# Gate projection of the mLSTM block recast as weight-stationary matmuls, with bias on ScalarE, a PE turn back to token rows, and scratch moved into HEAD and YC

A Trainium2 kernel in raw Bass, reviewed for correctness before it was run.

## The reference

~~~python
import jax, jax.numpy as jnp
from jax import lax
import numpy as np
D_MODEL = 2048
BATCH = 1
SEQ = 256
DEPTH = 2
MLSTM_WIDTH = D_MODEL
MLSTM_HEADS = 4
MLSTM_HEAD_DIM = MLSTM_WIDTH // MLSTM_HEADS
CHUNK = 128
QK_CONV = 5
FGATE_BIAS_LO = 3.0
FGATE_BIAS_HI = 6.0
CONV_WIDTH = D_MODEL
CONV_KERNEL = 31
EPS = 1e-6
_SIZES = (MLSTM_WIDTH,) * 5 + (4 * MLSTM_HEADS,) + (CONV_WIDTH,) * 3 + (D_MODEL,) * 2
N_IN = int(sum(_SIZES))
_OFFSETS = tuple(int(o) for o in np.cumsum(_SIZES)[:-1])
GATE_OFFSET = 5 * MLSTM_WIDTH
kernel_name = "bidir_mlstm_conformer_conv_gated_hybrid"
def rms_norm(x, w):
    xf = x.astype(jnp.float32)
    y = xf * lax.rsqrt(jnp.mean(xf * xf, axis=-1, keepdims=True) + EPS)
    return (y * w.astype(jnp.float32)).astype(x.dtype)
def layer_norm(x, w, b):
    xf = x.astype(jnp.float32)
    mu = jnp.mean(xf, axis=-1, keepdims=True)
    var = jnp.mean(jnp.square(xf - mu), axis=-1, keepdims=True)
    y = (xf - mu) * lax.rsqrt(var + EPS)
    return (y * w.astype(jnp.float32) + b.astype(jnp.float32)).astype(x.dtype)
def depthwise_conv(x, w):
    K = w.shape[0]
    return lax.conv_general_dilated(
        x, w[:, None, :].astype(x.dtype), window_strides=(1,),
        padding=[(K // 2, K // 2)],
        dimension_numbers=("NWC", "WIO", "NWC"),
        feature_group_count=x.shape[-1])
def mlstm_chunkwise(q, k, v, log_i, log_f):
    N, H, S, dh = q.shape
    nc = S // CHUNK
    def to_chunks(t):
        t = t.reshape((N, H, nc, CHUNK) + t.shape[3:])
        return jnp.moveaxis(t, 2, 0)
    xs = tuple(to_chunks(t) for t in (q, k, v, log_i, log_f))
    causal_in_chunk = jnp.tril(jnp.ones((CHUNK, CHUNK), dtype=bool))
    def step(carry, inp):
        C, n, m = carry
        qj, kj, vj, ij, fj = inp
        g = jnp.cumsum(fj, axis=-1)
        a = g + m[..., None]
        D = g[..., :, None] - g[..., None, :] + ij[..., None, :]
        D = jnp.where(causal_in_chunk, D, -jnp.inf)
        m_row = jnp.maximum(a, jnp.max(D, axis=-1))
        w_intra = jnp.exp(D - m_row[..., None])
        w_inter = jnp.exp(a - m_row)
        s = jnp.einsum("nhld,nhsd->nhls", qj, kj) * w_intra
        num = (jnp.einsum("nhls,nhse->nhle", s, vj)
               + w_inter[..., None] * jnp.einsum("nhld,nhde->nhle", qj, C))
        den = jnp.sum(s, axis=-1) + w_inter * jnp.einsum("nhld,nhd->nhl", qj, n)
        h = num / jnp.maximum(jnp.abs(den), jnp.exp(-m_row))[..., None]
        G = g[..., -1]
        b = G[..., None] - g + ij
        m_new = jnp.maximum(G + m, jnp.max(b, axis=-1))
        wk = jnp.exp(b - m_new[..., None])[..., None] * kj
        decay = jnp.exp(G + m - m_new)
        C_new = decay[..., None, None] * C + jnp.einsum("nhsd,nhse->nhde", wk, vj)
        n_new = decay[..., None] * n + jnp.sum(wk, axis=2)
        return (C_new, n_new, m_new), h
    init = (jnp.zeros((N, H, dh, dh), jnp.float32),
            jnp.zeros((N, H, dh), jnp.float32),
            jnp.zeros((N, H), jnp.float32))
    _, hs = lax.scan(step, init, xs)
    return jnp.moveaxis(hs, 0, 2).reshape(N, H, S, dh)
def hybrid_layer(x, norm_w, w_in, b_in, qk_conv_w, mlstm_norm_w, w_a,
                 dw_w, dw_b, ln_w, ln_b, w_b, w_out):
    B, S, _ = x.shape
    H, dh = MLSTM_HEADS, MLSTM_HEAD_DIM
    f32 = jnp.float32
    hn = rms_norm(x, norm_w)
    u = jnp.einsum("bsd,dn->bsn", hn, w_in) + b_in
    q, k, v, o, z_a, gates, glu_a, glu_b, z_b, g_a, g_b = jnp.split(u, _OFFSETS, axis=-1)
    qk = jax.nn.silu(depthwise_conv(jnp.concatenate([q, k], axis=-1), qk_conv_w))
    q, k = jnp.split(qk, 2, axis=-1)
    def heads(t):
        return t.reshape(B, S, H, dh).transpose(0, 2, 1, 3).astype(f32)
    qh, kh, vh = heads(q), heads(k) * (dh ** -0.5), heads(v)
    gates = gates.astype(f32).reshape(B, S, 4, H).transpose(2, 0, 3, 1)
    i_fw, f_fw, i_bw, f_bw = gates[0], gates[1], gates[2], gates[3]
    flip = lambda t: jnp.flip(t, axis=2)
    both = lambda fw, bw: jnp.concatenate([fw, flip(bw)], axis=0)
    h2 = mlstm_chunkwise(both(qh, qh), both(kh, kh), both(vh, vh),
                         both(i_fw, i_bw), jax.nn.log_sigmoid(both(f_fw, f_bw)))
    ht = h2[:B] + flip(h2[B:])
    ht = jax.nn.sigmoid(heads(o)) * ht
    ht = ht * lax.rsqrt(jnp.mean(ht * ht, axis=-1, keepdims=True) + EPS)
    ya = ht.transpose(0, 2, 1, 3).reshape(B, S, MLSTM_WIDTH) * mlstm_norm_w.astype(f32)
    ya = ya.astype(x.dtype) * jax.nn.silu(z_a)
    y_a = jnp.einsum("bsw,wd->bsd", ya, w_a)
    c = glu_a * jax.nn.sigmoid(glu_b)
    c = depthwise_conv(c, dw_w) + dw_b
    c = jax.nn.silu(layer_norm(c, ln_w, ln_b)) * jax.nn.silu(z_b)
    y_b = jnp.einsum("bsw,wd->bsd", c, w_b)
    merged = jax.nn.sigmoid(g_a) * y_a + jax.nn.sigmoid(g_b) * y_b
    return x + jnp.einsum("bsd,de->bse", merged, w_out)
def setup_inputs(seed: int = 0) -> dict:
    key = jax.random.key(seed)
    ks = jax.random.split(key, 16)
    f32 = jnp.float32
    L, D, H = DEPTH, D_MODEL, MLSTM_HEADS
    nrm = lambda k, shape, scale: scale * jax.random.normal(k, shape, f32)
    x = nrm(ks[0], (BATCH, SEQ, D), 1.0)
    norm_w = 1.0 + nrm(ks[1], (L, D), 0.02)
    w_in = nrm(ks[2], (L, D, N_IN), D ** -0.5)
    b_in = nrm(ks[3], (L, N_IN), 0.02)
    f_bias = jnp.linspace(FGATE_BIAS_LO, FGATE_BIAS_HI, H, dtype=f32)
    b_in = b_in.at[:, GATE_OFFSET + H:GATE_OFFSET + 2 * H].add(f_bias)
    b_in = b_in.at[:, GATE_OFFSET + 3 * H:GATE_OFFSET + 4 * H].add(f_bias)
    qk_conv_w = nrm(ks[4], (L, QK_CONV, 2 * MLSTM_WIDTH), QK_CONV ** -0.5)
    mlstm_norm_w = 1.0 + nrm(ks[5], (L, MLSTM_WIDTH), 0.02)
    w_a = nrm(ks[6], (L, MLSTM_WIDTH, D), MLSTM_WIDTH ** -0.5)
    dw_w = nrm(ks[7], (L, CONV_KERNEL, CONV_WIDTH), CONV_KERNEL ** -0.5)
    dw_b = nrm(ks[8], (L, CONV_WIDTH), 0.02)
    ln_w = 1.0 + nrm(ks[9], (L, CONV_WIDTH), 0.02)
    ln_b = nrm(ks[10], (L, CONV_WIDTH), 0.02)
    w_b = nrm(ks[11], (L, CONV_WIDTH, D), CONV_WIDTH ** -0.5)
    w_out = nrm(ks[12], (L, D, D), D ** -0.5)
    final_norm_w = 1.0 + nrm(ks[13], (D,), 0.02)
    return {"x": x, "norm_w": norm_w, "w_in": w_in, "b_in": b_in,
            "qk_conv_w": qk_conv_w, "mlstm_norm_w": mlstm_norm_w, "w_a": w_a,
            "dw_w": dw_w, "dw_b": dw_b, "ln_w": ln_w, "ln_b": ln_b, "w_b": w_b,
            "w_out": w_out, "final_norm_w": final_norm_w}
def reference(x, norm_w, w_in, b_in, qk_conv_w, mlstm_norm_w, w_a, dw_w, dw_b,
              ln_w, ln_b, w_b, w_out, final_norm_w):
    for l in range(DEPTH):
        x = hybrid_layer(x, norm_w[l], w_in[l], b_in[l], qk_conv_w[l], mlstm_norm_w[l],
                         w_a[l], dw_w[l], dw_b[l], ln_w[l], ln_b[l], w_b[l], w_out[l])
    return rms_norm(x, final_norm_w)
_drawn_inputs = setup_inputs
def setup_inputs(seed=0):
    import zlib
    import numpy as np
    out = dict(_drawn_inputs(seed))
    spreads = {}
    factors = {'norm_w': 3.038,
     'mlstm_norm_w': 6.278,
     'dw_b': 5.337,
     'ln_w': 8.0,
     'ln_b': 8.0,
     'final_norm_w': 2.778}
    for name, (base, spread) in spreads.items():
        noise = np.random.default_rng([zlib.crc32(name.encode()), seed]).standard_normal(out[name].shape)
        drawn = base * np.exp(spread * noise) if base else spread * noise
        out[name] = __import__('jax').numpy.asarray(drawn.astype(out[name].dtype))
    for name, factor in factors.items():
        out[name] = (out[name] * factor).astype(out[name].dtype)
    return out
~~~

## The kernel before

This version passed the check below.

Parts that the change does not touch are left out, as marked.

~~~python
from contextlib import ExitStack
import concourse.bass as bass
from concourse import mybir
F32 = mybir.dt.float32
F32R = mybir.dt.float32r
ALU = mybir.AluOpType
ACT = mybir.ActivationFunctionType
ds = bass.ds
P = 128
L = 2
D = 2048
S = 256
ST = S // P
KT = D // P
H = 4
HT = KT // H
DH = D // H
QK_TAPS = 5
DW_TAPS = 31
PAD = DW_TAPS // 2
CW = S + PAD
EPS = 1e-6
NG = 4 * H
GATE0 = 5 * D
GLU_A, GLU_B, Z_B, G_A, G_B = (GATE0 + NG + i * D for i in range(5))
EXP_CAP = 88.0
QC = 4
KQ = KT // QC
PC = 2 * P
N_GLU, N_HEAD, N_GA, N_ZB, N_GB, N_OUT = KT, 10 * H, KT, KT // 2, KT, KT // 2
AT_GLU = 0
AT_HEAD = AT_GLU + N_GLU
AT_GA = AT_HEAD + N_HEAD
AT_ZB = AT_GA + N_GA
AT_GB = AT_ZB + N_ZB
AT_OUT = AT_GB + N_GB
NP = AT_OUT + N_OUT
NORM_W = 0
B_MAIN, B_CONV = KT, 6 * KT
QK_W = 11 * KT
DW_W = QK_W + QK_TAPS * 2 * KT
MNORM_W, DW_B, LN_W, LN_B = (DW_W + (DW_TAPS + i) * KT for i in range(4))
PARS = LN_B + KT
PBLK = PARS // P
assert PBLK * P == PARS
Q_T, K_T, V_T, O_T, Z_T = (i * KT for i in range(5))
Y_SPLIT = 10
HEAD_STEPS = 108
LAYER_STEPS = 740
class Steps:
    def __init__(self, eng, sem):
        self.eng, self.sem, self.base, self.k, self.outer = eng, sem, 0, 0, []
    def mark(self, instruction):
        instruction.then_inc(self.sem, 1)
        self.k += 1
    def wait(self, back=0):
        self.eng.wait_ge(self.sem, self.base + (self.k - back))
    def enter(self, index, per):
        self.outer.append((self.base, self.k, per))
        self.base, self.k = self.eng.snap(self.base + index * per + self.k), 0
    def leave(self, rounds):
# ... lines 62 to 64 left out
def build_trunk(nc, x, norm_w, w_in, b_in, qk_conv_w, mlstm_norm_w, w_a, dw_w, dw_b,
                ln_w, ln_b, w_b, w_out, final_norm_w, out):
    with ExitStack() as ctx:
        def sb(name, shape, dt=F32):
            return ctx.enter_context(nc.sbuf_tensor(name, shape, dt))
        def sem(name):
            return ctx.enter_context(nc.semaphore(name))
        X = sb("X", [P, KT, S])
        Hs = sb("Hs", [P, KT, 2 * S], F32R)
        YC = sb("YC", [P, KT, 2 * S], F32R)
        CP = sb("CP", [P, KT * CW + PAD])
        M = sb("M", [P, KT, S])
        HEAD = sb("HEAD", [P, KT, S])
        QB = sb("QB", [P, HT, S])
        EW = sb("EW", [P, HT, S])
        QPAD = sb("QPAD", [P, 2, S + QK_TAPS - 1])
        T = sb("T", [P, 2, 2, S])
        ROWS = sb("ROWS", [2 * H, 2, S])
        ACC = sb("ACC", [P, 2, S])
        CWT = sb("CWT", [P, 2, DW_TAPS + 1])
        RR = sb("RR", [P, S])
        RAW = sb("RAW", [P, QC, KQ, PC])
        W = sb("W", [P, QC, 2, KQ, PC], F32R)
        PAR = sb("PAR", [P, L * PARS + KT])
        IDENT = sb("IDENT", [P, P])
        ONES = sb("ONES", [P, P])
        GBIAS = sb("GBIAS", [P, L, NG])
        GLOW = sb("GLOW", [P, ST, NG])
        GC = sb("GC", [P, ST, 4, 2 * H])
        CCOL = sb("CCOL", [P, ST, 2 * H])
        ECOL = sb("ECOL", [P, 2, H, ST])
        R4 = sb("R4", [P, 2 * ST])[:]
        EPSC = sb("EPSC", [P, 1])
        WH, WL = W[:, :, 0, :, :], W[:, :, 1, :, :]
        K_, V_, SO_ = (HEAD[:, HT * i:HT * (i + 1), :] for i in (0, 2, 3))
        VS = V_.rearrange("p (s a) b -> p s (a b)", s=ST)
        VB = HEAD[:, HT:HT + 2, :].rearrange("p a b -> p (a b)")
        KV_ = K_
        GW = HEAD[:, 2 * HT, :].rearrange("p (k g) -> p k g", k=KT)
        GS = YC[:, 0, :].rearrange("p (k g) -> p k g", k=KT)
        F_R, A_R, I_R, G_R, C_R, CB_R, Z_R, N_R = (HEAD[0:2 * H, i, :] for i in range(8))
        RS = EW[0:2 * H, 0:2, :]
        XROWS = M[:, :, :].rearrange("p (s a) b -> p s (a b)", s=ST)
        SQUARES = HEAD[:, :, :].rearrange("p (s a) b -> p s (a b)", s=ST)
        PROWS = CP[:, 0:(L * PBLK + 1) * P].rearrange("p (b c) -> p b c", c=P)
        ps = ctx.enter_context(nc.psum_tensor("ps", [P, 4, 2 * S], F32))
        px = ctx.enter_context(nc.psum_tensor("px", [P, 4, 2 * S], F32))
        x_rows_in = [sem(f"x_rows_in{i}") for i in range(2)]
        rows_in = sem("rows_in")
        raw_in = [sem(f"raw_in{c}") for c in range(QC)]
        gate_in = sem("gate_in")
        hi_made = sem("hi_made")
        lo_made = sem("lo_made")
        multiplied = sem("multiplied")
        low_out = sem("low_out")
        pairs_out = sem("pairs_out")
        ident_made, ones_made, pads_made = sem("ident_made"), sem("ones_made"), sem("pads_made")
        rows_turned = sem("rows_turned")
        par_first, par_made = sem("par_first"), sem("par_made")
        x_turned = sem("x_turned")
        x_in = sem("x_in")
        x_summed = sem("x_summed")
        x_total = sem("x_total")
        squared = sem("squared")
        sq_added = sem("sq_added")
        summed = sem("summed")
        rms_made, inv_spread = sem("rms_made"), sem("inv_spread")
        h_made, h_hi, h_lo = sem("h_made"), sem("h_hi"), sem("h_lo")
        gw_hi, gw_lo = sem("gw_hi"), sem("gw_lo")
        gates_mm, gates_low = sem("gates_mm"), sem("gates_low")
        gcols_made, grows_mm = sem("gcols_made"), sem("grows_mm")
        f_abs, f_exp, f_log = sem("f_abs"), sem("f_exp"), sem("f_log")
        m_made, rows_made, ccol_mm = sem("m_made"), sem("rows_made"), sem("ccol_mm")
        glu_sig = sem("glu_sig")
        qk_summed, qk_silu = sem("qk_summed"), sem("qk_silu")
        rs_made = sem("rs_made")
        scores, m_spread, e_spread = sem("scores"), sem("m_spread"), sem("e_spread")
        e_ready, exp_made, masked = sem("e_ready"), sem("exp_made"), sem("masked")
        heads_seen = sem("heads_seen")
        pw_made, pw_summed = sem("pw_made"), sem("pw_summed")
        dens, dens_inv, dens_spread = sem("dens"), sem("dens_inv"), sem("dens_spread")
        a_made = sem("a_made")
        v_bias_in = sem("v_bias_in")
# ... lines 148 to 169 left out
        out_v = out.rearrange("b (s p) d -> p (b s) d", p=P)
        row_loads = []
        def param_rows(row, src):
            n, done = src.shape[1], 0
            while done < n:
                at = row + done
                k = min(n - done, P - at % P)
                row_loads.append((PROWS[at % P:at % P + k, ds(at // P, L, PBLK), :],
                                  src[:, done:done + k, :].rearrange("l t c -> t l c")))
                done += k
        for column, vector in ((NORM_W, norm_w), (B_MAIN, b_in[:, 0:GATE0]),
                               (B_CONV, b_in[:, GATE0 + NG:]), (MNORM_W, mlstm_norm_w),
                               (DW_B, dw_b), (LN_W, ln_w), (LN_B, ln_b)):
            param_rows(column, vector.rearrange("l (t c) -> l t c", c=P))
        param_rows(QK_W, qk_conv_w.rearrange("l k (t c) -> l (k t) c", c=P))
        param_rows(DW_W, dw_w.rearrange("l k (t c) -> l (k t) c", c=P))
        row_loads += [(PROWS[0:KT, L * PBLK, :], final_norm_w.rearrange("(t c) -> t c", c=P)),
                      (GBIAS[:], b_in[:, GATE0:GATE0 + NG].partition_broadcast(P))]
        def par(l, column, count=1, step=1):
            return PAR[:, ds(l * PARS + column, count, step)]
        def conv_in(tile, tap):
            return CP[:, ds(tile * CW + tap, S)]
        def conv_out(tile, count):
            return CP[:, tile * CW:(tile + count) * CW].rearrange(
                "p (t c) -> p t c", c=CW)[:, :, PAD:CW]
        def spread(rows, count):
            return rows.unsqueeze(1).to_broadcast([P, count, S])
        def buf(g):
            return (EW, QB)[g % 2]
        def duo_buf(p):
            return buf(p // 2)[:, 2 * (p % 2):2 * (p % 2) + 2, :]
        block = ctx.enter_context(nc.Block())
        @block.sync
        def _(sp):
            for i in range(2):
                cols = slice(i * D // 2, (i + 1) * D // 2)
                sp.dma_start(XROWS[:, :, cols], x.rearrange("b (s p) d -> p (b s) d", p=P)[:, :, cols]
                             ).then_inc(x_rows_in[i], 16)
            for dst, src in row_loads:
                sp.dma_start(dst, src).then_inc(rows_in, 16)
            def load_pair(w, l, col, n):
                for c in range(QC):
                    sp.wait_ge(lo_made, n * QC + (c + 1))
                    sp.dma_start(RAW[:, c, :, :], w[l, :, c * KQ:(c + 1) * KQ, ds(col, PC)]
                                 ).then_inc(raw_in[c], 16)
            with sp.Fori(0, L) as l:
                load_pair(w_in_v, l, GLU_A, sp.snap(l * NP))
                sp.wait_ge(cb_lo, l * H + 1)
                sp.dma_start(GW, w_in_v[l, :, :, GATE0:GATE0 + NG]).then_inc(gate_in, 16)
                load_pair(w_in_v, l, GLU_B, sp.snap(l * NP + 1))
                with sp.Fori(1, N_GLU // 2) as j:
                    n = sp.snap(l * NP + AT_GLU + j * 2)
                    load_pair(w_in_v, l, j * PC + GLU_A, n)
                    load_pair(w_in_v, l, j * PC + GLU_B, n + 1)
                with sp.Fori(0, H) as h:
                    n = sp.snap(l * NP + AT_HEAD + h * 10)
                    sp.wait_ge(v_made, l * H + h + 1)
                    sp.dma_start(VB, b_in[ds(l, 1), ds(h * DH + V_T * P, DH)].partition_broadcast(P)
                                 ).then_inc(v_bias_in, 16)
                    for i, first in enumerate((K_T, Q_T, V_T, O_T, Z_T)):
                        load_pair(w_in_v, l, h * DH + first * P, n + 2 * i)
                        load_pair(w_in_v, l, h * DH + (first * P + PC), n + (2 * i + 1))
                with sp.Fori(0, N_GA // 2) as j:
                    n = sp.snap(l * NP + AT_GA + j * 2)
                    load_pair(w_in_v, l, j * PC + G_A, n)
                    load_pair(w_a_v, l, j * PC, n + 1)
                with sp.Fori(0, N_ZB) as j:
                    load_pair(w_in_v, l, j * PC + Z_B, sp.snap(l * NP + AT_ZB + j))
                with sp.Fori(0, N_GB // 2) as j:
                    n = sp.snap(l * NP + AT_GB + j * 2)
                    load_pair(w_in_v, l, j * PC + G_B, n)
                    load_pair(w_b_v, l, j * PC, n + 1)
                with sp.Fori(0, N_OUT) as j:
                    load_pair(w_out_v, l, j * PC, sp.snap(l * NP + AT_OUT + j))
            for i in range(2):
                for s in range(ST):
                    sp.wait_ge(y_rows[s], i + 1)
                    cols = slice(i * D // 2, (i + 1) * D // 2)
                    sp.dma_start(out_v[:, s, cols], XROWS[:, s, cols]).then_inc(stored, 16)
            sp.wait_ge(stored, 2 * 16 * ST)
        @block.gpsimd
        def _(pool):
            steps = Steps(pool, pool_steps)
            steps.mark(nc.gpsimd.memset(IDENT[:], 0.0))
            steps.wait()
            nc.gpsimd.affine_select(out=IDENT[:], in_=IDENT[:], compare_op=ALU.not_equal, fill=1.0,
                                    base=0, pattern=[[-1, P]], channel_multiplier=1
                                    ).then_inc(ident_made, 1)
            steps.mark(nc.gpsimd.memset(GC[:], 0.0))
            steps.mark(nc.gpsimd.memset(QPAD[:], 0.0))
            pool.wait_ge(rows_turned, 1)
            steps.mark(nc.gpsimd.memset(CP[:, 0:KT * CW].rearrange("p (t c) -> p t c", c=CW)
                                        [:, :, 0:PAD], 0.0))
            steps.mark(nc.gpsimd.memset(CP[:, KT * CW:], 0.0))
            steps.wait()
            pool.sem_inc(pads_made, 1)
            with pool.Fori(0, L) as l:
                n0 = pool.snap(l * NP)
                for c in range(QC):
                    pool.wait_ge(hi_made, n0 * QC + (c + 1))
                    nc.gpsimd.tensor_tensor(out=WL[:, c, :, :], in0=RAW[:, c, :, :],
                                            in1=WH[:, c, :, :].bitcast(F32), op=ALU.subtract
                                            ).then_inc(lo_made, 1)
                with pool.Fori(0, H) as h:
# ... lines 274 to 276 left out
                    for d in range(2):
                        sign = 1 - 2 * d
                        w = EW[:, 2 * d:2 * d + 2, :]
                        nc.gpsimd.affine_select(out=w, in_=w, compare_op=ALU.is_ge, fill=0.0,
                                                base=0, pattern=[[-P * sign, ST], [sign, S]],
                                                channel_multiplier=-sign).then_inc(masked, 1)
                    pool.wait_ge(v_bias_in, u * 16 + 16)
                    pool.wait_ge(pairs_out, l * NP + h * 10 + (AT_HEAD + 8))
                    nc.gpsimd.tensor_tensor(out=VS, in0=VS,
                                            in1=VB.unsqueeze(1).to_broadcast([P, ST, DH]),
                                            op=ALU.add).then_inc(v_made, 1)
        @block.scalar
        def _(act):
            def split_hi(n, c):
                act.wait_ge(raw_in[c], n * 16 + 16)
                act.wait_ge(multiplied, n * QC + (c + 1))
                nc.scalar.copy(WH[:, c, :, :], RAW[:, c, :, :]).then_inc(hi_made, 1)
            def low_half(n, k, bias=None):
                act.wait_ge(multiplied, n * QC + (k + 2) * QC)
                act.wait_ge(pairs_out, n + (k + 1))
# ... lines 297 to 305 left out
            def split_rest(n, k, first=1, last=QC):
                for c in range(first, last):
                    split_hi(n + (k + 1), c)
            def split_and_low(n, k, bias=None):
                split_rest(n, k, 0)
                low_half(n, k, bias)
# ... lines 312 to 330 left out
            act.wait_ge(x_turned, 2)
            nc.scalar.copy(X[:, KT // 2:KT, :], px[:].rearrange("p a (b c) -> p (a b) c", c=S)
                           ).then_inc(x_in, 1)
            act.wait_ge(par_first, 1)
            nc.scalar.copy(PAR[:, P:], ps[:].rearrange("p a b -> p (a b)")[:, P:L * PARS + KT]
                           ).then_inc(par_made, 1)
            def sigmoid_out(n, k, where, done):
                act.wait_ge(pairs_out, n + (k + 3))
                nc.scalar.activation(where, where, ACT.Sigmoid).then_inc(done, 1)
            with act.Fori(0, L) as l:
                n0 = act.snap(l * NP)
                split_hi(n0, 0)
                for p in range(KT // 2):
                    act.wait_ge(h_made, l * (KT // 2) + (p + 1))
                    nc.scalar.copy(Hs[:, 2 * p:2 * p + 2, 0:S], duo_buf(p)).then_inc(h_hi, 1)
                    if p in (0, 2, 4):
                        split_hi(n0, p // 2 + 1)
                act.wait_ge(gate_in, l * 16 + 16)
                nc.scalar.copy(GS[:, :, 0:NG], GW).then_inc(gw_hi, 1)
                def glu_bias(j, half):
                    return lambda t: par(l, j * 2 + (B_CONV + KT * half + t))
                split_and_low(n0, 0, glu_bias(0, 0))
                split_rest(n0, 1, 0, 1)
                act.wait_ge(gates_mm, l + 1)
                nc.scalar.copy(GLOW[:], px[:, 0:ST, NG:2 * NG]).then_inc(gates_low, 1)
                split_rest(n0, 1)
                low_half(n0, 1, glu_bias(0, 1))
                sigmoid_out(n0, 1, QB[:, 2:4, :], glu_sig)
                split_rest(n0, 2, 0, 1)
                act.wait_ge(grows_mm, l + 1)
                nc.scalar.activation(A_R, px[0:2 * H, 2, S:2 * S], ACT.Abs)
                nc.scalar.copy(I_R, px[0:2 * H, 2, 0:S]).then_inc(f_abs, 1)
                act.wait_ge(f_abs, l + 1)
                nc.scalar.activation(A_R, A_R, ACT.Exp, scale=-1.0).then_inc(f_exp, 1)
                act.wait_ge(f_exp, l + 1)
                nc.scalar.activation(A_R, A_R, ACT.Ln, bias=1.0).then_inc(f_log, 1)
                split_rest(n0, 2)
                low_half(n0, 2, glu_bias(1, 0))
# ... lines 369 to 381 left out
                with act.Fori(0, H) as h:
                    n = act.snap(l * NP + AT_HEAD + h * 10)
                    u = act.snap(l * H + h)
                    def bias(first):
                        return lambda t: par(l, h * HT + (B_MAIN + first + t))
                    split_rest(n, 0)
# ... lines 388 to 424 left out
                    act.wait_ge(ya_made, u + 1)
                    nc.scalar.copy(YC[:, ds(h * HT, HT), 0:S], KV_).then_inc(ya_hi, 1)
                with act.Fori(0, N_GA // 2) as j:
                    n = act.snap(l * NP + AT_GA + j * 2)
# ... lines 429 to 453 left out
                def cb_high(g):
                    act.wait_ge(cb_made, l * 4 + (g + 1))
                    nc.scalar.copy(YC[:, 4 * g:4 * g + 4, 0:S], buf(g)[:]).then_inc(cb_hi, 1)
                split_rest(n, 0)
                low_half(n, 0, zb_bias(0))
# ... lines 459 to 509 left out
                act.wait_ge(m_sum, l * (N_GB // 2) + (N_GB // 2 + 1))
                nc.scalar.copy(Hs[:, 12:16, 0:S], M[:, 12:16, :]).then_inc(m_hi, 1)
                split_hi(n + 2, 3)
                def out_duo(n, k, d):
# ... lines 514 to 532 left out
            for i in range(2):
                act.wait_ge(y_turned, 2 * i + 2)
                cols = slice(i * D // 2, (i + 1) * D // 2)
                nc.scalar.activation(XROWS[:, 1, cols], ps[:].rearrange("p a b -> p (a b)")[:, cols],
                                     ACT.Identity, scale=R4[:, 1:2]).then_inc(y_rows[1], 1)
        @block.vector
        def _(dve):
            steps = Steps(dve, dve_steps)
            v = nc.vector
            def split_lo(n, c):
                dve.wait_ge(hi_made, n * QC + (c + 1))
                v.tensor_tensor(WL[:, c, :, :], RAW[:, c, :, :], WH[:, c, :, :].bitcast(F32),
                                ALU.subtract).then_inc(lo_made, 1)
            def pair_out(n, k, dst):
                dve.wait_ge(low_out, n + (k + 1))
# ... lines 548 to 559 left out
            steps.mark(v.tensor_copy(X[:, 0:KT // 2, :],
                                     ps[:].rearrange("p a (b c) -> p (a b) c", c=S)))
            steps.wait()
            dve.sem_inc(pairs_out, 2)
            dve.wait_ge(x_summed, 2 * ST)
            v.tensor_tensor(R4[:, 0:ST], R4[:, 0:ST], R4[:, ST:2 * ST], ALU.add).then_inc(x_total, 1)
            dve.wait_ge(rows_turned, 1)
            v.tensor_copy(PAR[:, 0:P], ps[:, 0, 0:P]).then_inc(par_first, 1)
# ... lines 568 to 580 left out
            with dve.Fori(0, L) as l:
                steps.enter(l, LAYER_STEPS)
                n0 = dve.snap(l * NP)
                def norm_duo(p):
# ... lines 585 to 589 left out
                def duo_low(p):
                    dve.wait_ge(h_hi, l * (KT // 2) + (p + 1))
                    v.tensor_tensor(Hs[:, 2 * p:2 * p + 2, S:2 * S], duo_buf(p),
                                    Hs[:, 2 * p:2 * p + 2, 0:S].bitcast(F32), ALU.subtract
                                    ).then_inc(h_lo, 1)
                inverse_rms(l)
                dve.wait_ge(inv_spread, l + 1)
                norm_duo(0)
                for p in range(KT // 2):
                    if p + 1 < KT // 2:
                        norm_duo(p + 1)
                    duo_low(p)
                dve.wait_ge(gate_in, l * 16 + 16)
                dve.wait_ge(gw_hi, l + 1)
                v.tensor_tensor(GS[:, :, NG:2 * NG], GW, GS[:, :, 0:NG].bitcast(F32), ALU.subtract
                                ).then_inc(gw_lo, 1)
                taps = [k for k in range(DW_TAPS) if k != PAD] + [PAD]
                def conv_begin(tile):
                    steps.wait()
                    for t in range(2):
                        steps.mark(v.tensor_copy(CWT[:, t, 0:DW_TAPS],
                                                 par(l, tile + (DW_W + t), DW_TAPS, KT)))
                        steps.mark(v.tensor_copy(CWT[:, t, DW_TAPS:DW_TAPS + 1],
                                                 par(l, tile + (DW_B + t))))
                def conv_taps(tile, first, last):
                    for i in range(first, last):
                        k = taps[i]
                        for t in range(2):
                            steps.wait(1)
                            src, w = conv_in(tile + t, k), CWT[:, t, k:k + 1]
                            if i == 0:
                                steps.mark(v.tensor_scalar(ACC[:, t, :], src, w,
                                                           CWT[:, t, DW_TAPS:DW_TAPS + 1],
                                                           ALU.mult, ALU.add))
                            else:
                                dst = src if k == PAD else ACC[:, t, :]
                                steps.mark(v.scalar_tensor_tensor(
                                    out=dst, in0=src, scalar=w, in1=ACC[:, t, :],
                                    op0=ALU.mult, op1=ALU.add))
                def glu_mul(tile, unit):
                    dve.wait_ge(glu_sig, unit)
                    dst = CP[:, ds(tile * CW, 2 * CW)].rearrange("p (t c) -> p t c", c=CW)
                    steps.mark(v.tensor_tensor(dst[:, :, PAD:CW], QB[:, 0:2, :], QB[:, 2:4, :],
                                               ALU.mult))
                dve.wait_ge(lo_made, n0 * QC + 2 * QC)
                split_next(n0, 0)
                pair_out(n0, 0, QB[:, 0:2, :])
                split_lo(n0 + 2, 0)
                dve.wait_ge(gates_low, l + 1)
                dve.wait_ge(pads_made, 1)
                dve.wait_ge(par_made, 1)
                steps.mark(v.tensor_tensor(GLOW[:], GLOW[:],
                                           GBIAS[:, ds(l, 1), :].to_broadcast([P, ST, NG]), ALU.add))
                steps.wait()
                for group, (kind, row) in enumerate(((0, 0), (2, 0), (1, H), (3, H))):
                    g = slice(H * group, H * group + H)
                    i = v.tensor_tensor(GC[:, :, kind, row:row + H], px[:, 0:ST, g], GLOW[:, :, g],
                                        ALU.add)
                i.then_inc(gcols_made, 1)
                for c in range(1, QC):
                    split_lo(n0 + 2, c)
                pair_out(n0, 1, QB[:, 2:4, :])
                glu_mul(0, l * (N_GLU // 2) + 1)
                split_lo(n0 + 3, 0)
                dve.wait_ge(f_abs, l + 1)
                steps.mark(v.tensor_scalar(F_R, px[0:2 * H, 2, S:2 * S], 0.0, None, ALU.min))
                steps.mark(v.memset(Z_R, 0.0))
                steps.wait()
                dve.wait_ge(f_log, l + 1)
                steps.mark(v.tensor_tensor(F_R, F_R, A_R, ALU.subtract))
                steps.wait()
                steps.mark(v.tensor_tensor_scan(G_R, F_R, Z_R, 0.0, ALU.add, ALU.add))
                steps.wait()
                steps.mark(v.tensor_tensor(C_R, I_R, G_R, ALU.subtract))
                steps.wait()
                steps.mark(v.tensor_tensor_scan(ROWS[:, 0, :], C_R, C_R, 0.0, ALU.max, ALU.max))
                steps.mark(v.tensor_copy(CB_R, C_R[:, ::-1]))
                steps.wait(1)
                steps.mark(v.scalar_tensor_tensor(out=N_R, in0=G_R, scalar=-1.0, in1=ROWS[:, 0, :],
                                                  op0=ALU.mult, op1=ALU.subtract))
                steps.wait()
                steps.mark(v.tensor_scalar(N_R, N_R, EXP_CAP, None, ALU.min))
                steps.wait()
                v.tensor_copy(ROWS[:, 1, :], N_R[:, ::-1]).then_inc(m_made, 1)
                for c in range(1, QC):
# ... lines 675 to 708 left out
                with dve.Fori(0, H) as h:
# ... lines 710 to 719 left out
                    def narrow_conv(i, dst, first):
                        dve.wait_ge(pairs_out, n + (i + 3))
                        for tap in range(QK_TAPS):
                            for t in range(2):
                                src = QPAD[:, t, tap:tap + S]
                                w = par(l, h * HT + (QK_W + tap * 2 * KT + first + t))
                                if tap == 0:
                                    steps.mark(v.tensor_scalar(dst[:, t, :], src, w, None, ALU.mult))
                                    continue
                                steps.wait(1)
                                ins = v.scalar_tensor_tensor(out=dst[:, t, :], in0=src, scalar=w,
                                                             in1=dst[:, t, :], op0=ALU.mult,
# ... lines 732 to 792 left out
                    steps.mark(v.scalar_tensor_tensor(out=r4, in0=den, scalar=-1.0,
                                                      in1=ECOL[:, :, ds(h, 1), :],
                                                      op0=ALU.mult, op1=ALU.max))
                    steps.wait()
                    steps.mark(v.tensor_tensor(R4, R4, px[:, 1, 0:2 * ST], ALU.max))
                    steps.wait()
                    v.reciprocal(R4, R4).then_inc(dens_inv, 1)
                    split_lo(n + 7, 1)
# ... lines 801 to 807 left out
                    for d in range(2):
                        q = QB[:, 2 * d:2 * d + 2, :]
                        steps.mark(v.tensor_tensor(q, q, spread(px[:, 0, d * S:(d + 1) * S], 2),
                                                   ALU.mult))
                    steps.wait()
                    v.tensor_tensor(QB[:, 0:2, :], QB[:, 0:2, :], QB[:, 2:4, :], ALU.add
                                    ).then_inc(a_made, 1)
# ... lines 815 to 824 left out
                    steps.mark(v.tensor_tensor(EW[:, 0:2, :], EW[:, 0:2, :], EW[:, 2:4, :], ALU.add))
                    steps.wait()
                    v.tensor_tensor(EW[:, 0, :], EW[:, 0, :], EW[:, 1, :], ALU.add
                                    ).then_inc(ht_added, 1)
# ... lines 829 to 841 left out
                    pair_out(n, 9, QB[:, 2:4, :])
                    steps.wait()
                    for t in range(HT):
                        if t % 2 == 0:
# ... lines 846 to 891 left out
                for g in range(1, 4):
                    steps.wait()
                    steps.mark(v.tensor_tensor(EW[:], conv_out(0, 4) if g == 1 else EW[:],
                                               conv_out(4 * g, 4), ALU.add))
                steps.wait()
                v.tensor_tensor(EW[:, 0:2, :], EW[:, 0:2, :], EW[:, 2:4, :], ALU.add
                                ).then_inc(conv_made, 1)
# ... lines 899 to 903 left out
                steps.mark(v.tensor_scalar(RR[:], px[:, 0, 0:S], 1.0 / D, None, ALU.mult))
                steps.wait()
                for g in range(4):
                    v.tensor_tensor(conv_out(4 * g, 4), conv_out(4 * g, 4), spread(RR[:], 4),
                                    ALU.subtract).then_inc(centred, 1)
                    if g < 2:
                        split_lo(n + 2, g + 1)
                def add_c(g):
                    dve.wait_ge(c_sq, l * 4 + (g + 1))
                    if g > 1:
                        dve.wait_ge(c_added, l * 4 + (g - 1))
                    v.tensor_tensor(EW[:], EW[:], QB[:], ALU.add).then_inc(c_added, 1)
                add_c(1)
                split_lo(n + 2, 3)
# ... lines 918 to 930 left out
                split_lo(n + 4, 1)
                steps.wait()
                scale_c(0)
                split_lo(n + 4, 2)
# ... lines 935 to 954 left out
                def add_b(tile, unit, n, k):
                    dve.wait_ge(pairs_out, n + (k + 3))
                    dve.wait_ge(gb_sig, unit)
                    steps.mark(v.tensor_tensor(QB[:, 2:4, :], QB[:, 0:2, :], QB[:, 2:4, :],
                                               ALU.mult))
                    steps.wait()
                    m = M[:, ds(tile, 2), :]
                    v.tensor_tensor(m, m, QB[:, 2:4, :], ALU.add).then_inc(m_sum, 1)
                with dve.Fori(0, N_GB // 2 - 1) as j:
                    steps.enter(j, 1)
# ... lines 965 to 991 left out
                merged_low(3)
                steps.wait()
                split_lo(n, 3)
                def add_x(tile, n, k):
# ... lines 996 to 1026 left out
        def _(pe):
            mm = nc.tensor.matmul
            def multiply(n, k, act_in, made=None, base=0, size=KQ, late=None):
                q = k % 2
                for c in range(QC):
# ... lines 1032 to 1063 left out
            for half, bank in enumerate((ps, px)):
# ... lines 1065 to 1071 left out
                i.then_inc(x_turned, 1)
            pe.wait_ge(rows_in, 16 * len(row_loads))
            pe.wait_ge(pairs_out, 2)
            for b in range(L * PBLK + 1):
# ... lines 1076 to 1081 left out
            def sum_channels(bank, tiles, done):
                for t, tile in enumerate(tiles):
                    i = mm(px[:, bank, 0:S], ONES[:], tile, start=(t == 0),
                           stop=(t == len(tiles) - 1))
                i.then_inc(done, 1)
            def column_sums(tiles, first=True, last=True):
                for s in range(ST):
                    for t, tile in enumerate(tiles):
                        i = mm(px[:, s, 0:1], tile[:, s * P:(s + 1) * P], ONES[:, 0:1],
                               start=(first and t == 0), stop=(last and t == len(tiles) - 1))
                return i
            def spread_columns(bank, at, columns, done):
                for s in range(columns.shape[1]):
                    i = mm(px[:, bank, at + s * P:at + (s + 1) * P],
                           columns[:, s:s + 1].to_broadcast([P, P]), IDENT[:], start=True, stop=True)
                i.then_inc(done, 1)
            with pe.Fori(0, L) as l:
                n0 = pe.snap(l * NP)
                pe.wait_ge(inv_made, l + 1)
                spread_columns(0, S, R4[:, 0:ST], inv_spread)
                pe.wait_ge(par_made, 1)
                multiply(n0, 0, Hs, h_lo, l * (KT // 2), 2)
                pe.wait_ge(gw_lo, l + 1)
                for k in range(KT):
                    for s in range(ST):
                        mm(px[:, s, 0:2 * NG], Hs[:, k, s * P:(s + 1) * P], GS[:, k, 0:2 * NG],
                           start=(k == 0), stop=False)
                        i = mm(px[:, s, NG:2 * NG], Hs[:, k, S + s * P:S + (s + 1) * P],
                               GS[:, k, 0:NG], start=False, stop=(k == KT - 1))
                i.then_inc(gates_mm, 1)
                multiply(n0, 1, Hs)
                pe.wait_ge(gcols_made, l + 1)
                for kind in range(2):
                    for s in range(ST):
                        dst = px[0:2 * H, 2, kind * S + s * P:kind * S + (s + 1) * P]
                        mm(dst, GC[:, s, 2 * kind, :], IDENT[:], start=True, stop=False)
                        i = mm(dst, GC[:, ST - 1 - s, 2 * kind + 1, :], IDENT[:, ::-1],
                               start=False, stop=True)
                i.then_inc(grows_mm, 1)
                multiply(n0, 2, Hs)
                multiply(n0, 3, Hs)
                pe.wait_ge(rows_made, l + 1)
                for s in range(ST):
                    for b, rows in enumerate((C_R, CB_R, N_R, ROWS[:, 1, :])):
                        at = (b // 2) * 4 * ST * H + s * 4 * H + (b % 2) * 2 * H
                        i = mm(px[:, 3, at:at + 2 * H], rows[:, s * P:(s + 1) * P],
                               IDENT[0:2 * H, 0:2 * H], start=True, stop=True)
                i.then_inc(ccol_mm, 1)
                with pe.Fori(2, N_GLU // 2) as j:
                    n = pe.snap(l * NP + j * 2)
                    multiply(n, 0, Hs)
                    multiply(n, 1, Hs)
                with pe.Fori(0, H) as h:
                    n = pe.snap(l * NP + AT_HEAD + h * 10)
# ... lines 1136 to 1205 left out
                pe.wait_ge(squared, l * N_OUT + N_OUT)
                column_sums([EW[:, t, :] for t in range(2, 4)], first=False).then_inc(summed, 1)
            pe.wait_ge(rms_made, L + 1)
            for half in range(2):
# ... lines 1210 to 1217 left out
_INS = ["x", "norm_w", "w_in", "b_in", "qk_conv_w", "mlstm_norm_w", "w_a", "dw_w", "dw_b",
        "ln_w", "ln_b", "w_b", "w_out", "final_norm_w"]
_OUT = ((1, S, D), "float32")
def kernel(**inputs):
# ... lines 1222 to 1227 left out
    for name in _INS:
        a = _np.ascontiguousarray(inputs[name])
        arrays[f"in_{name}_dram"] = a
        args.append(nc.dram_tensor(f"in_{name}_dram", a.shape, _mybir.dt.from_np(a.dtype),
                                   kind="ExternalInput").ap())
    dt = _mybir.dt.from_np(_np.dtype(_OUT[1]))
    args.append(nc.dram_tensor("out_0_dram", _OUT[0], dt, kind="ExternalOutput").ap())
# ... lines 1235 to 1238 left out
~~~

## The change

The gate projection previously used the activations as the stationary operand and streamed only 32 or 16 gate columns per matmul. The new version makes the gate weights stationary, zero-padded to 128 columns inside `YC`, and streams the whole 512-column row of `Hs`, so 32 wide matmuls replace 64 narrow ones. ScalarE adds a per-partition bias while evacuating the low half, and VectorE adds the high half. Two small identity matmuls placed inside the next weight pair turn the gates back to token rows for `GC`.

~~~diff
--- before.py
+++ after.py
@@ -45,9 +45,9 @@
 assert PBLK * P == PARS
 Q_T, K_T, V_T, O_T, Z_T = (i * KT for i in range(5))
 Y_SPLIT = 10
 HEAD_STEPS = 108
-LAYER_STEPS = 740
+LAYER_STEPS = 739
 class Steps:
     def __init__(self, eng, sem):
         self.eng, self.sem, self.base, self.k, self.outer = eng, sem, 0, 0, []
     def mark(self, instruction):
@@ -87,10 +87,9 @@
         W = sb("W", [P, QC, 2, KQ, PC], F32R)
         PAR = sb("PAR", [P, L * PARS + KT])
         IDENT = sb("IDENT", [P, P])
         ONES = sb("ONES", [P, P])
-        GBIAS = sb("GBIAS", [P, L, NG])
-        GLOW = sb("GLOW", [P, ST, NG])
+        GBIAS = sb("GBIAS", [NG, L])
         GC = sb("GC", [P, ST, 4, 2 * H])
         CCOL = sb("CCOL", [P, ST, 2 * H])
         ECOL = sb("ECOL", [P, 2, H, ST])
         R4 = sb("R4", [P, 2 * ST])[:]
@@ -100,9 +99,10 @@
         VS = V_.rearrange("p (s a) b -> p s (a b)", s=ST)
         VB = HEAD[:, HT:HT + 2, :].rearrange("p a b -> p (a b)")
         KV_ = K_
         GW = HEAD[:, 2 * HT, :].rearrange("p (k g) -> p k g", k=KT)
-        GS = YC[:, 0, :].rearrange("p (k g) -> p k g", k=KT)
+        GS = YC[:, 0:KT // 2, :].rearrange("p k (a g) -> p (k a) g", a=2)
+        GLOW, GATES = HEAD[0:NG, 2 * HT + 1, :], HEAD[0:NG, 2 * HT + 2, :]
         F_R, A_R, I_R, G_R, C_R, CB_R, Z_R, N_R = (HEAD[0:2 * H, i, :] for i in range(8))
         RS = EW[0:2 * H, 0:2, :]
         XROWS = M[:, :, :].rearrange("p (s a) b -> p s (a b)", s=ST)
         SQUARES = HEAD[:, :, :].rearrange("p (s a) b -> p s (a b)", s=ST)
@@ -110,8 +110,9 @@
         ps = ctx.enter_context(nc.psum_tensor("ps", [P, 4, 2 * S], F32))
         px = ctx.enter_context(nc.psum_tensor("px", [P, 4, 2 * S], F32))
         x_rows_in = [sem(f"x_rows_in{i}") for i in range(2)]
         rows_in = sem("rows_in")
+        bias_in = sem("bias_in")
         raw_in = [sem(f"raw_in{c}") for c in range(QC)]
         gate_in = sem("gate_in")
         hi_made = sem("hi_made")
         lo_made = sem("lo_made")
@@ -130,9 +131,11 @@
         summed = sem("summed")
         rms_made, inv_spread = sem("rms_made"), sem("inv_spread")
         h_made, h_hi, h_lo = sem("h_made"), sem("h_hi"), sem("h_lo")
         gw_hi, gw_lo = sem("gw_hi"), sem("gw_lo")
+        gs_clear = sem("gs_clear")
         gates_mm, gates_low = sem("gates_mm"), sem("gates_low")
+        gates_made, gates_turned = sem("gates_made"), sem("gates_turned")
         gcols_made, grows_mm = sem("gcols_made"), sem("grows_mm")
         f_abs, f_exp, f_log = sem("f_abs"), sem("f_exp"), sem("f_log")
         m_made, rows_made, ccol_mm = sem("m_made"), sem("rows_made"), sem("ccol_mm")
         glu_sig = sem("glu_sig")
@@ -182,10 +185,9 @@
                                (DW_B, dw_b), (LN_W, ln_w), (LN_B, ln_b)):
             param_rows(column, vector.rearrange("l (t c) -> l t c", c=P))
         param_rows(QK_W, qk_conv_w.rearrange("l k (t c) -> l (k t) c", c=P))
         param_rows(DW_W, dw_w.rearrange("l k (t c) -> l (k t) c", c=P))
-        row_loads += [(PROWS[0:KT, L * PBLK, :], final_norm_w.rearrange("(t c) -> t c", c=P)),
-                      (GBIAS[:], b_in[:, GATE0:GATE0 + NG].partition_broadcast(P))]
+        row_loads.append((PROWS[0:KT, L * PBLK, :], final_norm_w.rearrange("(t c) -> t c", c=P)))
         def par(l, column, count=1, step=1):
             return PAR[:, ds(l * PARS + column, count, step)]
         def conv_in(tile, tap):
             return CP[:, ds(tile * CW + tap, S)]
@@ -206,8 +208,10 @@
                 sp.dma_start(XROWS[:, :, cols], x.rearrange("b (s p) d -> p (b s) d", p=P)[:, :, cols]
                              ).then_inc(x_rows_in[i], 16)
             for dst, src in row_loads:
                 sp.dma_start(dst, src).then_inc(rows_in, 16)
+            sp.dma_start(GBIAS[:], b_in[:, GATE0:GATE0 + NG].rearrange("l g -> g l"),
+                         allow_slow_non_contiguous=True).then_inc(bias_in, 16)
             def load_pair(w, l, col, n):
                 for c in range(QC):
                     sp.wait_ge(lo_made, n * QC + (c + 1))
                     sp.dma_start(RAW[:, c, :, :], w[l, :, c * KQ:(c + 1) * KQ, ds(col, PC)]
@@ -254,8 +258,9 @@
             steps.wait()
             nc.gpsimd.affine_select(out=IDENT[:], in_=IDENT[:], compare_op=ALU.not_equal, fill=1.0,
                                     base=0, pattern=[[-1, P]], channel_multiplier=1
                                     ).then_inc(ident_made, 1)
+            nc.gpsimd.memset(YC[:, 0:KT // 2, :].bitcast(F32), 0.0).then_inc(gs_clear, 1)
             steps.mark(nc.gpsimd.memset(GC[:], 0.0))
             steps.mark(nc.gpsimd.memset(QPAD[:], 0.0))
             pool.wait_ge(rows_turned, 1)
             steps.mark(nc.gpsimd.memset(CP[:, 0:KT * CW].rearrange("p (t c) -> p t c", c=CW)
@@ -345,15 +350,18 @@
                     nc.scalar.copy(Hs[:, 2 * p:2 * p + 2, 0:S], duo_buf(p)).then_inc(h_hi, 1)
                     if p in (0, 2, 4):
                         split_hi(n0, p // 2 + 1)
                 act.wait_ge(gate_in, l * 16 + 16)
+                act.wait_ge(gs_clear, 1)
                 nc.scalar.copy(GS[:, :, 0:NG], GW).then_inc(gw_hi, 1)
                 def glu_bias(j, half):
                     return lambda t: par(l, j * 2 + (B_CONV + KT * half + t))
                 split_and_low(n0, 0, glu_bias(0, 0))
                 split_rest(n0, 1, 0, 1)
+                act.wait_ge(bias_in, 16)
                 act.wait_ge(gates_mm, l + 1)
-                nc.scalar.copy(GLOW[:], px[:, 0:ST, NG:2 * NG]).then_inc(gates_low, 1)
+                nc.scalar.activation(GLOW, px[0:NG, 0, S:2 * S], ACT.Identity,
+                                     bias=GBIAS[:, ds(l, 1)]).then_inc(gates_low, 1)
                 split_rest(n0, 1)
                 low_half(n0, 1, glu_bias(0, 1))
                 sigmoid_out(n0, 1, QB[:, 2:4, :], glu_sig)
                 split_rest(n0, 2, 0, 1)
@@ -600,9 +608,9 @@
                         norm_duo(p + 1)
                     duo_low(p)
                 dve.wait_ge(gate_in, l * 16 + 16)
                 dve.wait_ge(gw_hi, l + 1)
-                v.tensor_tensor(GS[:, :, NG:2 * NG], GW, GS[:, :, 0:NG].bitcast(F32), ALU.subtract
+                v.tensor_tensor(GS[:, :, P:P + NG], GW, GS[:, :, 0:NG].bitcast(F32), ALU.subtract
                                 ).then_inc(gw_lo, 1)
                 taps = [k for k in range(DW_TAPS) if k != PAD] + [PAD]
                 def conv_begin(tile):
                     steps.wait()
@@ -635,20 +643,18 @@
                 split_next(n0, 0)
                 pair_out(n0, 0, QB[:, 0:2, :])
                 split_lo(n0 + 2, 0)
                 dve.wait_ge(gates_low, l + 1)
+                v.tensor_tensor(GATES, px[0:NG, 0, 0:S], GLOW, ALU.add).then_inc(gates_made, 1)
+                split_lo(n0 + 2, 1)
+                split_lo(n0 + 2, 2)
                 dve.wait_ge(pads_made, 1)
-                dve.wait_ge(par_made, 1)
-                steps.mark(v.tensor_tensor(GLOW[:], GLOW[:],
-                                           GBIAS[:, ds(l, 1), :].to_broadcast([P, ST, NG]), ALU.add))
-                steps.wait()
+                dve.wait_ge(gates_turned, l + 1)
                 for group, (kind, row) in enumerate(((0, 0), (2, 0), (1, H), (3, H))):
-                    g = slice(H * group, H * group + H)
-                    i = v.tensor_tensor(GC[:, :, kind, row:row + H], px[:, 0:ST, g], GLOW[:, :, g],
-                                        ALU.add)
+                    i = v.tensor_copy(GC[:, :, kind, row:row + H],
+                                      px[:, 0:ST, H * group:H * group + H])
                 i.then_inc(gcols_made, 1)
-                for c in range(1, QC):
-                    split_lo(n0 + 2, c)
+                split_lo(n0 + 2, 3)
                 pair_out(n0, 1, QB[:, 2:4, :])
                 glu_mul(0, l * (N_GLU // 2) + 1)
                 split_lo(n0 + 3, 0)
                 dve.wait_ge(f_abs, l + 1)
@@ -1102,15 +1108,19 @@
                 pe.wait_ge(par_made, 1)
                 multiply(n0, 0, Hs, h_lo, l * (KT // 2), 2)
                 pe.wait_ge(gw_lo, l + 1)
                 for k in range(KT):
+                    mm(px[:, 0, :], GS[:, k, 0:P], Hs[:, k, :], start=(k == 0), stop=False)
+                    i = mm(px[:, 0, S:2 * S], GS[:, k, P:2 * P], Hs[:, k, 0:S],
+                           start=False, stop=(k == KT - 1))
+                i.then_inc(gates_mm, 1)
+                def turn_gates():
+                    pe.wait_ge(gates_made, l + 1)
                     for s in range(ST):
-                        mm(px[:, s, 0:2 * NG], Hs[:, k, s * P:(s + 1) * P], GS[:, k, 0:2 * NG],
-                           start=(k == 0), stop=False)
-                        i = mm(px[:, s, NG:2 * NG], Hs[:, k, S + s * P:S + (s + 1) * P],
-                               GS[:, k, 0:NG], start=False, stop=(k == KT - 1))
-                i.then_inc(gates_mm, 1)
-                multiply(n0, 1, Hs)
+                        i = mm(px[:, s, 0:NG], GATES[:, s * P:(s + 1) * P], IDENT[0:NG, 0:NG],
+                               start=True, stop=True)
+                    i.then_inc(gates_turned, 1)
+                multiply(n0, 1, Hs, late=turn_gates)
                 pe.wait_ge(gcols_made, l + 1)
                 for kind in range(2):
                     for s in range(ST):
                         dst = px[0:2 * H, 2, kind * S + s * P:kind * S + (s + 1) * P]
~~~

## The check

The check is the build for the chip, then a run in the instruction-level simulator with its race detector on. The run must end, and the outputs must be finite and agree with the reference within bounds. The ways it can end:

A. it passes
B. a data race: two accesses to the same memory (SBUF, PSUM or DRAM) that nothing orders, a PSUM bank conflict among them
C. a semaphore race: a wait that different increments can meet, or an increment or clear that is not ordered with a wait and can change what the wait sees
D. deadlock or hang: instructions wait on each other for ever, whether the build finds the cycle, the simulator stops, or the run times out
E. NaN or inf turns up in an output or on the way
F. wrong values: finite, but they differ from the reference by more than the check allows
G. a read of memory that was never written or still holds another tile's data, or an access out of bounds
H. the build refuses the kernel: no space, an operand or instruction that the hardware rules do not allow, or a check of the builder such as low-precision accumulation
I. the chip stops the program with an error

## The review, before the run

**PSUM bank 0 of px.** The first matmul, `mm(px[:, 0, :], GS[:, k, 0:P], Hs[:, k, :], start=(k == 0)...)`, fills 512 fp32 columns, exactly one bank. The second adds into `S:2*S` with `start=False`.
- Columns 0:S hold hi·hi. Columns S:2S hold W_hi·H_lo + W_lo·H_hi. These are the same three products as before.
- The bank earlier held the inverse-RMS spread read by `norm_duo`. PE waits on `gw_lo`, which follows every `norm_duo` on VectorE, so that read is finished.
- Only the second matmul carries `stop`. The old code also left its first columns without one, and it passed.

**Evacuation and turn.** The order is `gates_mm`, ScalarE reads S:2S, `gates_low`, VectorE reads 0:S, `gates_made`, PE overwrites banks 0 and 1, `gates_turned`, VectorE copies to `GC`, `gcols_made`. No two engines hold one px bank together. Each semaphore rises by one per layer and is awaited at `l + 1`.

**GS padding.** GS is 16 × 256 words over `YC[:, 0:8, :]`.
- Columns 16:128 and 144:256 are never written by the gate code. The memset covers all of them in layer 0, and `gs_clear` reaches PE through ScalarE and VectorE.
- In layer 1 they hold finite leftovers of `cb`. A stationary column affects only its own output partition, and only `px[0:NG]` is read, so clearing once is enough.
- Layer 0's PE reads of `YC` precede layer 1's write, because `split_hi(n0, c)` waits on `multiplied` through the last output pair.

**HEAD scratch.** GLOW is tile 9 and GATES is tile 10. GW is tile 8 and the gate rows are tiles 0 to 7, so nothing overlaps. Tiles 8 to 11 become V only in the head loop, after VectorE has waited on `gates_turned`. The preamble's squares precede `h_made`.

**Deadlock.** VectorE needs `split_lo(n0 + 2, 0)` before it produces `gates_made`. That needs pair 1, chunk 0 multiplied, and ScalarE also splits that chunk before it evacuates GLOW.
- `turn_gates` therefore must not run before chunk 0 of `multiply(n0, 1, Hs, late=turn_gates)`.
- Chunks 1 and 2 of pair n0+2 are split before the `gates_turned` wait and need only PE chunks 1 and 2, which do not depend on VectorE's later wait. Chunk 3 is split afterwards.
- Any hook position after chunk 0 works. The code that calls `late` is not shown, but its name and the 1, 2 / 3 split fit a late position.

**Removed waits.** `par_made` is no longer awaited on VectorE. PE still waits on it before pair 0, and ScalarE writes PAR before every `h_hi`, so `gates_low` covers it. GC's clearing is still covered by `pads_made`.

**Counts.** Exactly one `steps.mark` disappears, so 740 becomes 739. The GATES add uses its own semaphore. `rows_in` follows `len(row_loads)`, and `bias_in` reaches 16 once.

**Bias and layout.** GBIAS is [16, 2], with gates on partitions, matching `px[0:NG]`. The dynamic `ds(l, 1)` bias pointer follows the existing `par(l, ...)` pattern. The turn gives [128, 16] per token tile, and the four group copies keep the old mapping. The fp32 identity product preserves values. The GATES add has one PSUM input, within the limit in the Trainium skill's "PSUM — Partial Sum Buffer".

**Bias DMA.** It has a strided last dimension, which the Trainium skill's "DMA: Bandwidth & Descriptors" says lowers to one descriptor per element. With 32 elements that is only slow, and the call passes an explicit allowance.

**Least trusted.** `memset(YC[:, 0:KT // 2, :].bitcast(F32), 0.0)` is, in the code shown, the only write into an F32R matmul operand through an F32 view. A build rule about producers of F32R operands would object here, although zero needs no rounding. The DMA keyword and the hidden `late` hook come next.

A 68%, B 4%, C 2%, D 6%, E 1%, F 4%, G 3%, H 11%, I 1%.
Forecast: A.

## The result

The version passed the check.

## Which parts matter

Each of these was run through the same check:

- the change without its part at lines 210 to 258 (from `def load_pair(w, l, col, n):`) of the kernel before: deadlocked ("DeadlockException: Deadlock detected! / simulate(): machine quiescent with 42 timeline(s) still parked — deadlock: /   core 0 I-10023: parked on DeviceAcquire { device: Engine { engine: Activation, component: WAIT_STAGE }, role: OTHER, parts: DeviceParts { mask: 65535, mode: 0 } }")
- the change without its part at lines 349 to 355 (from `nc.scalar.copy(GS[:, :, 0:NG], GW).then_inc(gw_hi, 1)`) of the kernel before: was refused by the build ("AssertionError: tensor_copy partition size mismatch: AP[0] has 16 partitions, AP[1] has 128 partitions /   line 1242, in kernel: build_trunk(nc, *args) /   line 293, in build_trunk: @block.scalar")
- the change without its part at lines 604 to 1112 (from `v.tensor_tensor(GS[:, :, NG:2 * NG], GW, GS[:, :, 0:NG].bitcast(F32), `) of the kernel before: was refused by the build ("IndexError: too many indices for AP: access pattern is 2-dimensional, but 3 were indexed /   line 1243, in kernel: build_trunk(nc, *args) /   line 546, in build_trunk: @block.vector")

## Why

The change passed. These places carried the most risk.

**The turn inside the next pair.** In code order, ScalarE runs `split_rest(n0, 1, 0, 1)`, which waits for chunk 0 of pair n0+1 to be multiplied. It then waits on `gates_mm` and writes `GLOW`. VectorE runs `split_lo(n0 + 2, 0)`, which needs ScalarE's high half of chunk 0 of pair n0+2, then waits on `gates_low` and raises `gates_made`.

PE must therefore multiply chunk 0 before `turn_gates` waits on `gates_made`; a call before chunk 0 would close a cycle. The code that calls `late` is left out. The pass, taken with this chain, implies that the call comes after chunk 0. The other side is safe too: `split_lo(n0 + 2, 1)` and `split_lo(n0 + 2, 2)` come before the wait on `gates_turned` and need nothing from PE later than chunk 2 of pair n0+1. Other hook positions were not run.

**Bank 0 of `px`.** The first matmul writes 512 fp32 columns, one whole bank, with `start=(k == 0)`. The second adds into `S:2 * S` with `start=False`, where the first has already written. The bank then passes from PE to ScalarE (`gates_mm`), to VectorE (`gates_low`), back to PE (`gates_made`), and to VectorE (`gates_turned`). Setting `start` on the second matmul would clear the written-bits of the whole bank and spoil the sum; this was not run.

**The padding of `GS`.** The stationary operand is 128 columns wide, but the gate code writes only 16 columns of each half. The `memset` on `YC[:, 0:KT // 2, :]` fills the rest before the first layer's gate weights are written there. `gs_clear` reaches PE through ScalarE (`gw_hi`) and VectorE (`gw_lo`). In the second layer the padding holds what the first left in `YC`. Each stationary column feeds only its own output partition, and of this product only `px[0:NG]` is read. The first layer's reads of `YC` are over by then, because `split_hi(n0, c)` waits on `multiplied` through the preceding output pair.

**The one-time producers.** The run without lines 210 to 258 lacked the bias DMA and the `memset`, the only increments of `bias_in` and `gs_clear`. It deadlocked, with an instruction parked at Activation's `WAIT_STAGE`. In code order the first waiter is ScalarE at `act.wait_ge(gs_clear, 1)`, and what it waits for is the missing GpSimd `memset`. `act.wait_ge(bias_in, 16)` comes later. The message does not name the semaphore, so this placing rests on the code.

**Scratch and shapes.** `GLOW` and `GATES` take tiles 9 and 10 of `HEAD`, beside `GW` in tile 8 and the gate rows in tiles 0 to 7. The other two runs kept old code against the new shapes. Without the ScalarE part, the old copy met a 16-partition `GLOW` and 128 partitions of `px`. Without the VectorE and PE part, three indices met a two-dimensional pattern. The build refused both, so these layout changes must move together.

**Counts.** One `steps.mark` leaves the layer, and `LAYER_STEPS` falls from 740 to 739. Had 740 stayed, the second layer's plain `steps.wait()` calls would ask for one step more than had been marked, unless the left-out `leave` catches it; not run.

**The dropped wait.** VectorE's printed wait on `par_made` is gone. PE waits on it before pair 0, and `gates_mm` and `gates_low` carry that order on to VectorE.

The evidence does not settle whether the zero padding was needed: the `memset` was never removed with its wait while the DMA stayed.

## On a chip

No time is shown, so whether the 32 wide matmuls beat the 64 narrow ones on a chip is open. The Trainium skill's "DMA: Bandwidth & Descriptors" says a strided last dimension becomes one descriptor per element, which for 32 bias values concerns speed only. Nothing shown says how the chip rounds F32R operands, so agreement there rests on the simulator alone.

## The review in hindsight

The forecast was right. The deciding step was the deadlock trace: it put `split_lo(n0 + 2, 0)` and ScalarE's split of the same chunk before `gates_made`, concluded that `turn_gates` must not run before chunk 0, and then showed that chunks 1 and 2 need nothing from the later wait. It said openly that the code that calls `late` is not shown, and the pass agrees with a position after chunk 0.

The padding argument also holds: a stationary column reaches only its own output partition, and of that product only `px[0:NG]` is read.

The place it trusted least, the `memset` through `.bitcast(F32)` into an F32R operand, was accepted by the build here, so the largest share of doubt, H at 11%, did not come true. No real flaw in the reasoning shows.

## What to carry to other kernels

When an engine gains a wait in the middle of a software pipeline, list what the producer of that signal must finish first, and check that none of it lies after the wait on the waiting engine. When a buffer changes shape, move every reader and writer with it, and check that every new one-time wait has its increment: here two half-moved versions were refused by the build and one without its producers hung. When matmuls that are still accumulating share a PSUM bank and quadrant, check that none but the first issued there carries the start flag, since the Trainium skill's "PSUM — Partial Sum Buffer" says it clears the written-bits of the whole bank in the quadrants it writes.
